# Two-layer modulated transformer with compressed-block and differential attention

A Trainium2 kernel in Tile, and a series of changes to it. Each change is traced through the code, then its result is given.

The kernel keeps 256 tokens feature-major in `xT` and runs two layers, each with attention and a squared-ReLU MLP, scaled and shifted by modulation vectors whose partial sums `ada_tile` computes piece by piece between weight loads. The projection and MLP weights arrive by DMA into `raw` tiles and are split into a high and a low part, `wH` and `wL`, and TensorE accumulates three products per weight tile into PSUM tiles of one bank each. Most projections use the four-slot pool `mmp`; the others, norms, transposes, scores and attention outputs use the four-slot pool `sdp`. ScalarE and VectorE empty those banks into SBUF and compute the softmax, and GpSimd supplies the power for the per-head norms. Ordering comes from the tracked reads and writes of tiles, from the `issue_after` edges of the `ada` loads, and from pool slots, which return once every access to a tile has finished.

## The inputs

The reference program's inputs, by name, type and shape:

~~~text
x: float32 [1, 256, 2048]
c: float32 [1, 2048]
positions: int32 [1, 256]
ada_w: float32 [2, 2048, 12288]
ada_b: float32 [2, 12288]
attn_norm_g: float32 [2, 2048]
mlp_norm_g: float32 [2, 2048]
mlp_w1: float32 [2, 2048, 8192]
mlp_w2: float32 [2, 8192, 2048]
nsa_w_in: float32 [1, 2048, 5168]
nsa_w_out: float32 [1, 2048, 2048]
nsa_q_norm: float32 [1, 128]
nsa_k_norm: float32 [1, 3, 128]
nsa_cmp_pos: float32 [1, 2, 32, 128]
nsa_cmp_w1: float32 [1, 2, 32, 128, 256]
nsa_cmp_w2: float32 [1, 2, 256, 128]
diff_w_in: float32 [1, 2048, 6144]
diff_w_out: float32 [1, 2048, 2048]
diff_q_norm: float32 [1, 128]
diff_k_norm: float32 [1, 128]
diff_lambda: float32 [1, 4, 128]
diff_sub_norm: float32 [1, 256]
~~~

## The kernel

This version passes the check below.

~~~python
import math
from contextlib import ExitStack
import numpy as np
import concourse.bacc as bacc
import concourse.bass as bass
import concourse.tile as tile
from concourse import mybir
from concourse.bass_utils import run_bass_kernel_spmd
F32 = mybir.dt.float32
F32R = mybir.dt.float32r
BF16 = mybir.dt.bfloat16
I32 = mybir.dt.int32
AF = mybir.ActivationFunctionType
ALU = mybir.AluOpType
PSUM = bass.MemoryType.PSUM
P = 128
T = 256
TT = T // P
D = 2048
KT = D // P
DFF = 8192
DEPTH = 2
HP_OFF = 0
DH = 128
HALF = DH // 2
EPS = 1e-6
THETA = 10000.0
NEG = -1e30
HEADS = 16
GROUPS = 4
CMP_BLOCK = 32
CMP_STRIDE = 16
NCMP = (T - CMP_BLOCK) // CMP_STRIDE + 1
LAM_INIT = 0.8 - 0.6 * math.exp(-0.3 * 1)
GATE_PAD = 128
WS_COLS = 3 * 512 + GATE_PAD
NVEC = 6 * KT
SM_C = 0
SM_B = SM_C + KT
SM_AG = SM_B + DEPTH * NVEC
SM_MG = SM_AG + DEPTH * KT
SM_POS = SM_MG + DEPTH * KT
SM_SUB = SM_POS + 2 * CMP_BLOCK
SM_N = SM_SUB + 2
ROW_Q, ROW_KC, ROW_KS, ROW_KW, ROW_DQ, ROW_DK, ROW_LAM = 0, 1, 2, 3, 4, 5, 6
CO_ID, CO_INV, CO_RM, CO_M0 = 0, 128, 192, 193
CO_N = CO_M0 + 288
def build(nc, a):
    with tile.TileContext(nc) as tc, ExitStack() as ctx:
        emit(ctx, tc, nc, a)
def emit(ctx, tc, nc, a):
    pool = lambda name, **kw: ctx.enter_context(tc.tile_pool(name=name, **kw))
    cst = pool("cst", bufs=1)
    xp = pool("xp", bufs=1)
    actp = pool("actp", bufs=8)
    rawp = pool("rawp", bufs=5)
    adap = pool("adap", bufs=3)
    whp = pool("whp", bufs=3)
    wlp = pool("wlp", bufs=3)
    kvp = pool("kvp", bufs=1)
    sm = pool("sm", bufs=2)
    wkp = pool("wkp", bufs=1)
    mmp = pool("mmp", bufs=4, space=PSUM)
    sdp = pool("sdp", bufs=4, space=PSUM)
    V, S, G, TE = nc.vector, nc.scalar, nc.gpsimd, nc.tensor
    def act(out, in_, func=AF.Copy, **kw):
        S.activation(out=out, in_=in_, func=func, **kw)
    def tt(out, in0, in1, op):
        V.tensor_tensor(out=out, in0=in0, in1=in1, op=op)
    def stt(out, in0, scalar, in1, op0, op1, **kw):
        V.scalar_tensor_tensor(out, in0, scalar, in1, op0=op0, op1=op1, **kw)
    def ts(out, in0, s1, s2, op0, op1=None):
        if op1 is None:
            V.tensor_scalar(out, in0, s1, None, op0=op0)
        else:
            V.tensor_scalar(out, in0, s1, s2, op0=op0, op1=op1)
    def sd(name):
        return sdp.tile([P, 512], F32, tag="sd", name=name)
    smallT = cst.tile([P, SM_N], F32, name="smallT")
    nc.scalar.dma_start(smallT, a["smallT"])
    co = cst.tile([P, CO_M0], F32, name="co")
    nc.scalar.dma_start(co, a["consts"][:, :CO_M0])
    posi = cst.tile([P, 3], I32, name="posi")
    nc.scalar.dma_start(posi, a["posT"])
    xT = xp.tile([P, KT, T], F32, name="xT")
    for q in range(4):
        nc.scalar.dma_start(xT[:, q * 4:(q + 1) * 4, :], a["xT"][:, q * 4:(q + 1) * 4, :])
    ident = co[:, CO_ID:CO_ID + P]
    ones = cst.tile([P, P], F32, name="ones")
    V.memset(ones, 1.0)
    nhalf = cst.tile([P, 8], F32, name="nhalf")
    V.memset(nhalf, -0.5)
    maskb = cst.tile([P, 288], BF16, name="maskb")
    with tc.tile_pool(name="mkp", bufs=1) as mkp:
        mk = mkp.tile([P, 288], F32, name="mk")
        nc.scalar.dma_start(mk, a["consts"][:, CO_M0:CO_N])
        V.tensor_copy(maskb, mk)
    identb = cst.tile([P, P], BF16, name="identb")
    V.tensor_copy(identb, ident)
    mask0 = maskb[:, 0:272]
    maskA = maskb[:, 272:288]
    causal = maskb[:, 0:P]
    rowmask = co[:16, CO_RM:CO_RM + 1]
    cbc = cst.tile([P, D], F32, name="cbc")
    cs = cst.tile([P, KT], F32, name="cs")
    cT = smallT[:, SM_C:SM_C + KT]
    act(cs, cT, AF.Exp, scale=-1.0)
    ts(cs, cs, 1.0, None, ALU.add)
    V.reciprocal(cs, cs)
    tt(cs, cs, cT, ALU.mult)
    for q in range(4):
        ps = sd("cps")
        for j in range(4):
            dg = sm.tile([P, P], F32, tag="dg", name="dg", bufs=1)
            ts(dg, ident, cs[:, q * 4 + j:q * 4 + j + 1], None, ALU.mult)
            TE.matmul(ps[:, j * P:(j + 1) * P], ones, dg, start=True, stop=True)
        act(cbc[:, q * 512:(q + 1) * 512], ps)
    adaacc = {}
    mod = cst.tile([P, DEPTH, 6, KT], F32, name="mod")
    bT = smallT[:, SM_B:SM_B + DEPTH * NVEC].rearrange("p (l v) -> p l v", l=DEPTH)
    last_load = [None]
    def acc_tile(l, vec):
        if (l, vec) not in adaacc:
            adaacc[l, vec] = sm.tile([P, KT, 2], F32, tag="adaacc", name="adaacc", bufs=3)
        return adaacc[l, vec]
    def ada_tile(l, vec, kt):
        e = vec * KT + kt
        for j in range(2):
            r = adap.tile([P, 1024], F32, tag="ada", name="adaraw")
            if last_load[0] is not None:
                with tc.issue_after(last_load[0]):
                    nc.sync.dma_start(r, a["adaT"][l, e, :, j * 1024:(j + 1) * 1024])
            else:
                nc.sync.dma_start(r, a["adaT"][l, e, :, j * 1024:(j + 1) * 1024])
            stt(r, r, 1.0, cbc[:, j * 1024:(j + 1) * 1024], ALU.mult, ALU.mult,
                accum_out=acc_tile(l, vec)[:, kt, j:j + 1])
    def ada_one(l, vec, kt):
        e = vec * KT + kt
        ac = acc_tile(l, vec)
        stt(mod[:, l, vec, kt:kt + 1], ac[:, kt, 0:1], bT[:, l, e:e + 1], ac[:, kt, 1:2], ALU.add, ALU.add)
    def ada_vec(l, vec):
        e = vec * KT
        m = mod[:, l, vec, :]
        tt(m, acc_tile(l, vec)[:, :, 0], acc_tile(l, vec)[:, :, 1], ALU.add)
        tt(m, m, bT[:, l, e:e + KT], ALU.add)
    ada_q = []
    for l in range(DEPTH):
        for vec in range(6):
            if (l, vec) in ((0, 0), (0, 1)):
                continue
            for kt in range(KT):
                ada_q.append((l, vec, kt))
    ada_pos = [0]
    ada_credit = [0.0]
    def ada_step(rate):
        ada_credit[0] += rate
        while ada_credit[0] >= 1.0 - 1e-9 and ada_pos[0] < len(ada_q):
            l, vec, kt = ada_q[ada_pos[0]]
            ada_tile(l, vec, kt)
            ada_pos[0] += 1
            ada_credit[0] -= 1.0
            if kt == KT - 1:
                ada_vec(l, vec)
    def ada_until(l, vec):
        while ada_pos[0] < len(ada_q) and ada_q[ada_pos[0]][:2] <= (l, vec):
            ada_credit[0] = 0.0
            ada_step(1.0)
    def split(raw, n=1024):
        with tc.high_priority(offset=HP_OFF):
            return split_(raw, n)
    def split_(raw, n=1024):
        H = whp.tile([P, 1024], F32R, tag="wh", name="wH")
        L = wlp.tile([P, 1024], F32R, tag="wl", name="wL")
        act(H[:, :n], raw[:, :n])
        tt(L[:, :n], raw[:, :n], H[:, :n].bitcast(F32), ALU.subtract)
        return H, L
    def load(src, n=1024):
        raw = rawp.tile([P, 1024], F32, tag="raw", name="raw")
        with tc.high_priority(offset=HP_OFF):
            last_load[0] = nc.sync.dma_start(raw[:, :n], src).ins
        return raw
    def act_tile(name):
        return actp.tile([P, 2, 4, T], F32R, tag="act", name=name)
    def xs_mm(ps, tiles, kt, t, H, L, off, n, first, last):
        at = tiles[kt // 4]
        xh = at[:, 0, kt % 4, t * P:(t + 1) * P]
        xl = at[:, 1, kt % 4, t * P:(t + 1) * P]
        TE.matmul(ps, xh, H[:, off:off + n], start=first, stop=False)
        TE.matmul(ps, xh, L[:, off:off + n], start=False, stop=False)
        TE.matmul(ps, xl, H[:, off:off + n], start=False, stop=last)
    def ws_mm(ps, tiles, kt, H, L, off, first, last):
        at = tiles[kt // 4]
        xh = at[:, 0, kt % 4, :]
        xl = at[:, 1, kt % 4, :]
        TE.matmul(ps, H[:, off:off + P], xh, start=first, stop=False)
        TE.matmul(ps, H[:, off:off + P], xl, start=False, stop=False)
        TE.matmul(ps, L[:, off:off + P], xh, start=False, stop=last)
    def mm_tile(name):
        return mmp.tile([P, 512], F32, tag="mm", name=name)
    def xs_group(name, srcs, tiles, rate):
        ps = [mm_tile(f"{name}{t}") for t in range(TT)]
        for u in range(4):
            for hf in range(2):
                H, L = split(load(srcs(u)[:, hf * 1024:(hf + 1) * 1024]))
                for j in range(2):
                    kt = u * 4 + hf * 2 + j
                    for t in range(TT):
                        xs_mm(ps[t], tiles, kt, t, H, L, j * 512, 512, kt == 0, kt == KT - 1)
            ada_step(rate)
        return ps
    def ws_group(name, srcs, tiles, rate):
        ps = [mm_tile(f"{name}{t}") for t in range(2)]
        for u in range(4):
            for hf in range(2):
                H, L = split(load(srcs(u)[:, hf * 1024:(hf + 1) * 1024]))
                for j in range(2):
                    kt = u * 4 + hf * 2 + j
                    for n in range(4):
                        ws_mm(ps[n // 2][:, (n % 2) * T:(n % 2 + 1) * T], tiles, kt, H, L,
                              j * 512 + n * P, kt == 0 and n % 2 == 0, kt == KT - 1 and n % 2 == 1)
            ada_step(rate)
        return ps
    class Stats:
        def __init__(self):
            self.acc = None
        def add(self, kt):
            if self.acc is None:
                self.t = wkp.tile([P, 3, T], F32, tag="PT", name="nst", bufs=2)
                self.acc = self.t[:, 0, :]
                act(self.acc, xT[:, kt, :], AF.Square)
                return
            sq = sm.tile([P, T], F32, tag="nsq", name="nsq")
            act(sq, xT[:, kt, :], AF.Square)
            tt(self.acc, self.acc, sq, ALU.add)
        def rstd(self):
            ps = sd("nps")
            TE.matmul(ps[:, :T], ones, self.acc, start=True, stop=True)
            v = self.t[:, 1, :]
            ts(v, ps[:, :T], 1.0 / D, EPS, ALU.mult, ALU.add)
            y = sm.tile([P, T], F32, tag="nsq", name="ny")
            act(y, v, AF.Ln)
            act(y, y, AF.Exp, scale=-0.5)
            u = sm.tile([P, T], F32, tag="nsq", name="nu")
            stt(u, y, -0.5, v, ALU.mult, ALU.mult)
            tt(u, u, y, ALU.mult)
            r = self.t[:, 2, :]
            stt(r, u, 1.5, y, ALU.add, ALU.mult)
            return r
    def modulate(tiles, kt, rstd, A, sh):
        t = sm.tile([P, T], F32, tag="nsq", name="nt")
        stt(t, xT[:, kt, :], A, rstd, ALU.mult, ALU.mult)
        H = tiles[kt // 4][:, 0, kt % 4, :]
        act(H, t, AF.Identity, bias=sh)
        stt(tiles[kt // 4][:, 1, kt % 4, :], t, sh, H.bitcast(F32), ALU.add, ALU.subtract)
    Amod = cst.tile([P, DEPTH, 2, KT], F32, name="Amod")
    ag = smallT[:, SM_AG:SM_AG + DEPTH * KT].rearrange("p (l k) -> p l k", l=DEPTH)
    mg = smallT[:, SM_MG:SM_MG + DEPTH * KT].rearrange("p (l k) -> p l k", l=DEPTH)
    def make_A(l, which):
        stt(Amod[:, l, which, :], mod[:, l, 1 if which == 0 else 4, :], 1.0,
            (ag if which == 0 else mg)[:, l, :], ALU.add, ALU.mult)
    st = Stats()
    for kt in range(KT):
        st.add(kt)
    rstd = st.rstd()
    inv = co[:, CO_INV:CO_INV + HALF]
    trc = cst.tile([P, 3, HALF], F32, name="trc")
    trs = cst.tile([P, 3, 2, HALF], F32, name="trs")
    def trig():
        with tc.tile_pool(name="trp", bufs=1) as tp:
            pf = tp.tile([P, 3], F32, name="pf")
            V.tensor_copy(pf, posi)
            ang = tp.tile([P, 3, HALF], F32, name="ang")
            for i in range(3):
                ts(ang[:, i, :], inv, pf[:, i:i + 1], None, ALU.mult)
            magic = 1.5 * 2.0 ** 23
            kf = tp.tile([P, 3, HALF], F32, name="kf")
            ts(kf, ang, 1.0 / (2 * math.pi), magic, ALU.mult, ALU.add)
            ts(kf, kf, magic, None, ALU.subtract)
            kh = tp.tile([P, 3, HALF], F32, name="kh")
            ts(kh, kf, 2.0 ** -11, magic, ALU.mult, ALU.add)
            ts(kh, kh, magic, 2.0 ** 11, ALU.subtract, ALU.mult)
            tt(kf, kf, kh, ALU.subtract)
            p1 = 6.28125
            p2 = float(np.float32(round((2 * math.pi - p1) * 2 ** 22) / 2 ** 22))
            p3 = float(np.float32(2 * math.pi - p1 - p2))
            for p in (p1, p2, p3):
                stt(ang, kh, -p, ang, ALU.mult, ALU.add)
                stt(ang, kf, -p, ang, ALU.mult, ALU.add)
            pi = 3.1415925
            ts(ang, ang, pi, -pi, ALU.min, ALU.max)
            act(trs[:, :, 1, :], ang, AF.Sin)
            ts(trs[:, :, 0, :], trs[:, :, 1, :], -1.0, None, ALU.mult)
            stt(ang, ang, -1.0, ang, ALU.mult, ALU.max)
            ts(ang, ang, -1.0, math.pi / 2, ALU.mult, ALU.add)
            act(trc, ang, AF.Sin)
    trig()
    def rope_table(row, lo, n, name):
        rb = sm.tile([P, 2, HALF], F32, tag="rb", name="rb", bufs=1)
        nc.scalar.dma_start(rb.rearrange("p a b -> p (a b)"),
                            a["rows"][:, row * DH:(row + 1) * DH].to_broadcast([P, DH]))
        tab = cst.tile([P, 2, 2, 2, HALF], F32, tag="tab", name=name, bufs=2)
        c, s = tab[:, 0, 0:n], tab[:, 1, 0:n]
        tt(c, trc[:, lo:lo + n].unsqueeze(2).to_broadcast([P, n, 2, HALF]),
           rb.unsqueeze(1).to_broadcast([P, n, 2, HALF]), ALU.mult)
        for hh in range(2):
            tt(s[:, :, hh, :], trs[:, lo:lo + n, hh, :],
               rb[:, 1 - hh, :].unsqueeze(1).to_broadcast([P, n, HALF]), ALU.mult)
        return (tab[:, 0].rearrange("p t h e -> p t (h e)"), tab[:, 1])
    def sumsq(src, n, name):
        ss = sm.tile([P, 4], F32, tag="ss", name=name, bufs=4)
        for h in range(n):
            jk = sm.tile([P, DH], F32, tag="jk", name="jk", bufs=1)
            act(jk[:src.shape[0], :], src[:, h, :], AF.Square, accum_out=ss[:src.shape[0], h:h + 1])
        return ss
    def rope(dst, src, tab, t, n, np_=P):
        C, Sn = tab
        t2 = sm.tile([P, 4, DH], F32, tag="t2", name="t2", bufs=1)
        tt(dst, src, C[:np_, t].unsqueeze(1).to_broadcast([np_, n, DH]), ALU.mult)
        for hh in range(2):
            tt(t2[:np_, :n, hh * HALF:(hh + 1) * HALF], src[:, :, (1 - hh) * HALF:(2 - hh) * HALF],
               Sn[:np_, t, hh].unsqueeze(1).to_broadcast([np_, n, HALF]), ALU.mult)
        tt(dst, dst, t2[:np_, :n], ALU.add)
    def k_norm_rope(src, tab, t, n, np_=P):
        ss = sumsq(src, n, "kss")
        r = sm.tile([P, 4], F32, tag="ss", name="krs", bufs=4)
        ts(r[:np_, :n], ss[:np_, :n], 1.0 / DH, EPS, ALU.mult, ALU.add)
        G.tensor_tensor(out=r[:np_, :n], in0=r[:np_, :n], in1=nhalf[:np_, :n], op=ALU.pow)
        kn = sm.tile([P, 4, DH], F32, tag="qr", name="kn")
        for h in range(n):
            act(kn[:np_, h, :], src[:, h, :], AF.Copy, scale=r[:np_, h:h + 1])
        kr = sm.tile([P, 4, DH], F32, tag="qr", name="kr")
        rope(kr[:np_, :n], kn[:np_, :n], tab, t, n, np_)
        return kr
    def q_norm_rope(src, tab, t):
        ss = sumsq(src, 4, "qss")
        qs = sm.tile([P, 2, 4], F32, tag="qs", name="qs", bufs=4)
        ts(qs[:, 0], ss, EPS * DH, None, ALU.add)
        G.tensor_tensor(out=qs[:, 0], in0=qs[:, 0], in1=nhalf[:, :4], op=ALU.pow)
        ts(qs[:, 1], qs[:, 0], -1.0, None, ALU.mult)
        qr = sm.tile([P, 4, DH], F32, tag="qr", name="qr")
        rope(qr, src, tab, t, 4)
        return qr, qs
    def transpose4(src):
        ps = sd("tps")
        for h in range(4):
            TE.transpose(ps[:, h * P:(h + 1) * P], src[:, h, :], ident)
        return ps.rearrange("p (h t) -> p h t", h=4)
    def w_out_phase(name, src, tiles, l, rate):
        stn = Stats()
        for nb in range(4):
            ps = ws_group(f"{name}{nb}_", lambda u: src[nb, u], tiles, rate)
            if nb == 0:
                ada_until(l, 2)
            for n in range(4):
                kt = nb * 4 + n
                stt(xT[:, kt, :], ps[n // 2][:, (n % 2) * T:(n % 2 + 1) * T], mod[:, l, 2, kt:kt + 1],
                    xT[:, kt, :], ALU.mult, ALU.add)
                stn.add(kt)
        return stn
    def mlp(l, stn, rates, final):
        ada_until(l, 4)
        make_A(l, 1)
        r = stn.rstd()
        h2 = [act_tile(f"h2_{l}_{i}") for i in range(4)]
        for kt in range(KT):
            modulate(h2, kt, r, Amod[:, l, 1, kt:kt + 1], mod[:, l, 3, kt:kt + 1])
        stx = Stats()
        for c in range(4):
            hid = [act_tile(f"hd_{l}_{c}_{i}") for i in range(4)]
            for nb in range(4):
                ps = ws_group(f"m1_{l}_{c}_{nb}_", lambda u: a["w1"][l, c * 4 + nb, u], h2, rates[c == 0])
                for b in range(2):
                    rl = sm.tile([P, 512], F32, tag="qr", name="rl")
                    act(rl, ps[b], AF.Relu)
                    sq = sm.tile([P, 512], F32, tag="pp", name="sq", bufs=4)
                    act(sq, rl, AF.Square)
                    kt = nb * 4 + b * 2
                    H = hid[nb][:, 0, b * 2:b * 2 + 2, :]
                    act(H, sq.rearrange("p (a t) -> p a t", a=2))
                    tt(hid[nb][:, 1, b * 2:b * 2 + 2, :], sq.rearrange("p (a t) -> p a t", a=2),
                       H.bitcast(F32), ALU.subtract)
            if c == 0:
                ada_until(l, 5)
            for nb in range(4):
                ps = ws_group(f"m2_{l}_{c}_{nb}_", lambda u: a["w2"][l, c, nb, u], hid, rates[0])
                for n in range(4):
                    kt = nb * 4 + n
                    stt(xT[:, kt, :], ps[n // 2][:, (n % 2) * T:(n % 2 + 1) * T],
                        mod[:, l, 5, kt:kt + 1], xT[:, kt, :], ALU.mult, ALU.add)
                    if c == 3 and not final:
                        stx.add(kt)
                if c == 3 and final:
                    nc.scalar.dma_start(a["out"][:, nb * 4:(nb + 1) * 4, :], xT[:, nb * 4:(nb + 1) * 4, :])
        return stx
    h = [act_tile(f"h_{i}") for i in range(4)]
    kT = kvp.tile([P, GROUPS, 528], F32, tag="kT", name="kT")
    Vt = kvp.tile([P, TT, 2, 512], F32, tag="Vt", name="Vt")
    vcmp = cst.tile([16, GROUPS, DH], F32, name="vcmp")
    gate = cst.tile([P, TT, 48], F32, name="gate")
    kcT = [actp.tile([P, GROUPS, 272], F32, tag="act", name=f"kcT{i}") for i in range(2)]
    for i in range(2):
        V.memset(kcT[i][:, :, 256:272], 0.0)
    ps_c = [[mm_tile(f"psc{i}{b}") for b in range(2)] for i in range(2)]
    ps_v = [sd(f"psv{t}") for t in range(TT)]
    ps_g = sd("psg")
    for kt in range(KT):
        ada_tile(0, 1, kt)
        ada_tile(0, 0, kt)
        ada_one(0, 1, kt)
        ada_one(0, 0, kt)
        stt(Amod[:, 0, 0, kt:kt + 1], mod[:, 0, 1, kt:kt + 1], 1.0, ag[:, 0, kt:kt + 1], ALU.add, ALU.mult)
        H, L = split(load(a["ws"][kt, :, :1024]))
        H2, L2 = split(load(a["ws"][kt, :, 1024:], WS_COLS - 1024), WS_COLS - 1024)
        modulate(h, kt, rstd, Amod[:, 0, 0, kt:kt + 1], mod[:, 0, 0, kt:kt + 1])
        f, la = kt == 0, kt == KT - 1
        for i in range(2):
            for n in range(4):
                ws_mm(ps_c[i][n // 2][:, (n % 2) * T:(n % 2 + 1) * T], h, kt, H, L, i * 512 + n * P, f and n % 2 == 0,
                      la and n % 2 == 1)
        for t in range(TT):
            xs_mm(ps_v[t], h, kt, t, H2, L2, 0, 512, f, la)
        ws_mm(ps_g[:, :T], h, kt, H2, L2, 512, f, la)
    for i in range(2):
        for b in range(2):
            act(kcT[i][:, b * 2:b * 2 + 2, 0:T], ps_c[i][b].rearrange("p (g t) -> p g t", g=2))
    for t in range(TT):
        act(Vt[:, t, 0, :], ps_v[t])
    gT = wkp.tile([P, T], F32, tag="PcT", name="gT", bufs=2)
    act(gT[:48, :], ps_g[:48, :T])
    for t in range(TT):
        ps = sd("gps")
        TE.transpose(ps[:, :48], gT[:48, t * P:(t + 1) * P], ident[:48, :48])
        act(gate[:, t, :], ps[:, :48], AF.Exp, scale=-1.0)
    ts(gate, gate, 1.0, None, ALU.add)
    V.reciprocal(gate, gate)
    tab_c = rope_table(ROW_KC, 2, 1, "tab_c")
    posE = smallT[:, SM_POS:SM_POS + 2 * CMP_BLOCK]
    w2c = wkp.tile([P, 2, 2, DH], F32, tag="qT", name="w2c", bufs=1)
    nc.scalar.dma_start(w2c, a["cw2"])
    for i in range(2):
        hp = sd("hidps")
        kv = kcT[i].rearrange("p g (n l) -> p l g n", l=CMP_STRIDE)
        for lu in range(4):
            raws = [load(a["cw1"][i, lu, :, q * 1024:(q + 1) * 1024]) for q in range(2)]
            bl = actp.tile([P, 8, 4, 16], F32, tag="act", name="bl")
            l0 = lu * 8
            n0 = l0 // CMP_STRIDE
            tt(bl, kv[:, l0 % CMP_STRIDE:l0 % CMP_STRIDE + 8, :, n0:n0 + 16],
               posE[:, i * CMP_BLOCK + l0:i * CMP_BLOCK + l0 + 8].unsqueeze(2).unsqueeze(3)
               .to_broadcast([P, 8, 4, 16]), ALU.add)
            for j in range(8):
                TE.matmul(hp[:64, :256], bl[:, j].rearrange("p g n -> p (g n)"),
                          raws[j // 4][:, j % 4 * 256:(j % 4 + 1) * 256], start=(l0 + j == 0), stop=(l0 + j == 31))
            ada_step(0.7)
        e = wkp.tile([64, 256], F32, tag="PcT", name="he", bufs=2)
        act(e, hp[:64, :256], AF.Exp, scale=-1.0)
        ts(e, e, 1.0, None, ALU.add)
        V.reciprocal(e, e)
        tt(e, hp[:64, :256], e, ALU.mult)
        tp = sd("htp")
        for f in range(2):
            TE.transpose(tp[:, f * 64:(f + 1) * 64], e[:, f * P:(f + 1) * P], ident[:64, :64])
        if i == 0:
            hT = wkp.tile([P, 2, 64], F32, tag="PcT", name="hT", bufs=2)
            V.tensor_copy(hT, tp[:, :128].rearrange("p (f n) -> p f n", f=2))
            kp = sd("kcp")
            for f in range(2):
                TE.matmul(kp[:64, :DH], hT[:, f, :], w2c[:, 0, f, :], start=(f == 0), stop=(f == 1))
            kr = k_norm_rope(kp[:64, :DH].unsqueeze(1), tab_c, 0, 1, 64)
            kq = sd("kcq")
            TE.transpose(kq[:, :64], kr[:64, 0, :], ident[:64, :64])
            V.tensor_copy(kT[:, :, 256:272], kq[:, :64].rearrange("p (g n) -> p g n", g=4))
        else:
            hT = wkp.tile([P, 2, 64], F32, tag="PcT", name="hTv", bufs=2)
            V.tensor_copy(hT, tp[:, :128].rearrange("p (f n) -> p f n", f=2))
            vp = sd("vcp")
            for g in range(4):
                for f in range(2):
                    TE.matmul(vp[:16, g * DH:(g + 1) * DH], hT[:, f, g * 16:(g + 1) * 16], w2c[:, 1, f, :],
                              start=(f == 0), stop=(f == 1))
            ts(vcmp.rearrange("p g d -> p (g d)"), vp[:16, :], rowmask, None, ALU.mult)
    tab_ks = rope_table(ROW_KS, 0, 2, "tab_ks")
    tab_kw = rope_table(ROW_KW, 0, 2, "tab_kw")
    NR = 0.8
    blocks = a["wi"]
    for bi, tab, offs in ((0, tab_ks, (128, 0)), (1, tab_kw, (272, 400))):
        ps = xs_group(f"k{bi}_", lambda u: blocks[bi, u], h, NR)
        for t in range(TT):
            kr = k_norm_rope(ps[t].rearrange("p (g d) -> p g d", g=4), tab, t, 4)
            tp = transpose4(kr)
            act(kT[:, :, offs[t]:offs[t] + P], tp)
    ps = xs_group("vw_", lambda u: blocks[2, u], h, NR)
    for t in range(TT):
        act(Vt[:, t, 1, :], ps[t])
    tab_q = rope_table(ROW_Q, 0, 2, "tab_q")
    o = []
    for g in range(GROUPS):
        ps = xs_group(f"q{g}_", lambda u: blocks[3 + g, u], h, NR)
        qT = wkp.tile([P, 4, TT, P], F32, tag="qT", name="qT", bufs=1)
        qss = []
        for t in range(TT):
            qr, qs = q_norm_rope(ps[t].rearrange("p (g d) -> p g d", g=4), tab_q, t)
            qss.append(qs)
            tp = transpose4(qr)
            act(qT[:, :, t, :], tp)
        og = act_tile(f"o_{g}")
        o.append(og)
        for r in range(4):
            hd = g * 4 + r
            kg = kT[:, g]
            Pt = []
            for t in range(TT):
                s1 = sd("sc1")
                Pm = sm.tile([P, 528], F32, tag="pp", name="Pm", bufs=4)
                mx = sm.tile([P, 3], F32, tag="mx", name="mx", bufs=4)
                su = sm.tile([P, 3], F32, tag="mx", name="su", bufs=4)
                if t == 0:
                    TE.matmul(s1[:, :272], qT[:, r, t, :], kg[:, 128:400], start=True, stop=False)
                    TE.matmul(s1[:, :272], identb, mask0, start=False, stop=True)
                    segs = ((2, s1[:, 144:272], Pm[:, 0:128]), (1, s1[:, 0:128], Pm[:, 128:256]),
                            (0, s1[:, 128:144], Pm[:, 512:528]))
                else:
                    s2 = sd("sc2")
                    TE.matmul(s1[:, :272], qT[:, r, t, :], kg[:, 0:272], start=True, stop=False)
                    TE.matmul(s1[:, 0:128], identb, causal, start=False, stop=False)
                    TE.matmul(s1[:, 256:272], identb, maskA, start=False, stop=True)
                    TE.matmul(s2[:, :256], qT[:, r, t, :], kg[:, 272:528], start=True, stop=False)
                    TE.matmul(s2[:, 128:256], identb, causal, start=False, stop=True)
                    segs = ((2, s2[:, 0:256], Pm[:, 256:512]), (1, s1[:, 0:256], Pm[:, 0:256]),
                            (0, s1[:, 256:272], Pm[:, 512:528]))
                for b, src, _ in segs:
                    V.tensor_reduce(out=mx[:, b:b + 1], in_=src, axis=mybir.AxisListType.X, op=ALU.max)
                ts(mx, mx, qss[t][:, 1, r:r + 1], None, ALU.mult)
                for b, src, dst in segs:
                    act(dst, src, AF.Exp, scale=qss[t][:, 0, r:r + 1], bias=mx[:, b:b + 1],
                        accum_out=su[:, b:b + 1])
                V.reciprocal(su, su)
                tt(su, su, gate[:, t, hd:hd + 33:16], ALU.mult)
                for b, _, dst in segs:
                    ts(dst, dst, su[:, b:b + 1], None, ALU.mult)
                Pt.append(Pm)
            PT = wkp.tile([P, 2, 384], F32, tag="PT", name="PT", bufs=2)
            PcT = wkp.tile([16, TT, P], F32, tag="PcT", name="PcT", bufs=2)
            for br in range(2):
                pp = sd("ptps")
                if br == 0:
                    srcs = (Pt[0][:, 128:256], Pt[1][:, 128:256], Pt[1][:, 0:128])
                else:
                    srcs = (Pt[0][:, 0:128], Pt[1][:, 256:384], Pt[1][:, 384:512])
                for j, s_ in enumerate(srcs):
                    TE.transpose(pp[:, j * P:(j + 1) * P], s_, ident)
                TE.transpose(pp[:16, 384:512], Pt[br][:, 512:528], ident)
                if br == 0:
                    act(PT[:, br, :], pp[:, :384])
                else:
                    V.tensor_copy(PT[:, br, :], pp[:, :384])
                V.tensor_copy(PcT[:, br, :], pp[:16, 384:512])
            ops = sd("ops")
            for br in range(2):
                TE.matmul(ops[:, 0:T], Vt[:, 0, br, g * DH:(g + 1) * DH], PT[:, br, 0:T],
                          start=(br == 0), stop=False)
                TE.matmul(ops[:, P:T], Vt[:, 1, br, g * DH:(g + 1) * DH], PT[:, br, T:384],
                          start=False, stop=False)
            TE.matmul(ops[:, 0:T], vcmp[:, g, :], PcT.rearrange("p a b -> p (a b)"), start=False, stop=True)
            act(og[:, 0, r, :], ops[:, 0:T])
            tt(og[:, 1, r, :], ops[:, 0:T], og[:, 0, r, :].bitcast(F32), ALU.subtract)
    stn = w_out_phase("nwo", a["nwo"], o, 0, NR)
    stx = mlp(0, stn, (0.3, 1.0), False)
    ada_until(1, 1)
    make_A(1, 0)
    r = stx.rstd()
    h1 = [act_tile(f"h1_{i}") for i in range(4)]
    for kt in range(KT):
        modulate(h1, kt, r, Amod[:, 1, 0, kt:kt + 1], mod[:, 1, 0, kt:kt + 1])
    tab_dq = rope_table(ROW_DQ, 0, 2, "tab_dq")
    tab_dk = rope_table(ROW_DK, 0, 2, "tab_dk")
    lamb = sm.tile([P, 4, DH], F32, tag="t2", name="lamb", bufs=1)
    nc.scalar.dma_start(lamb.rearrange("p a b -> p (a b)"),
                        a["rows"][:, ROW_LAM * DH:(ROW_LAM + 4) * DH].to_broadcast([P, 4 * DH]))
    lamt = cst.tile([P, 4], F32, name="lamt")
    lj = sm.tile([P, DH], F32, tag="jk", name="lj", bufs=1)
    for i in range(2):
        stt(lj, lamb[:, 2 * i, :], 1.0, lamb[:, 2 * i + 1, :], ALU.mult, ALU.mult,
            accum_out=lamt[:, i:i + 1])
    act(lamt[:, 0:2], lamt[:, 0:2], AF.Exp)
    tt(lamt[:, 2:3], lamt[:, 0:1], lamt[:, 1:2], ALU.subtract)
    ts(lamt[:, 3:4], lamt[:, 2:3], LAM_INIT, -1.0, ALU.add, ALU.mult)
    nlam = lamt[:, 3:4]
    subg = cst.tile([P, 2], F32, name="subg")
    ts(subg, smallT[:, SM_SUB:SM_SUB + 2], 1.0 - LAM_INIT, None, ALU.mult)
    DR = 0.75
    od = []
    for g in range(4):
        ps = xs_group(f"dv{g}_", lambda u: a["di"][g * 3, u], h1, DR)
        vd = kvp.tile([P, TT, 512], F32, tag="Vt", name="vd", bufs=1)
        for t in range(TT):
            act(vd[:, t, :], ps[t])
        kd = kvp.tile([P, 4, TT, P], F32, tag="kT", name="kd", bufs=1)
        ps = xs_group(f"dk{g}_", lambda u: a["di"][g * 3 + 1, u], h1, DR)
        for t in range(TT):
            kr = k_norm_rope(ps[t].rearrange("p (g d) -> p g d", g=4), tab_dk, t, 4)
            act(kd[:, :, t, :], transpose4(kr))
        ps = xs_group(f"dq{g}_", lambda u: a["di"][g * 3 + 2, u], h1, DR)
        qT = wkp.tile([P, 4, TT, P], F32, tag="qT", name="dqT", bufs=1)
        qss = []
        for t in range(TT):
            qr, qs = q_norm_rope(ps[t].rearrange("p (g d) -> p g d", g=4), tab_dq, t)
            qss.append(qs)
            act(qT[:, :, t, :], transpose4(qr))
        og = act_tile(f"od_{g}")
        od.append(og)
        for hh in range(2):
            aT = wkp.tile([P, 2, 384], F32, tag="PT", name="aT", bufs=2)
            aps = sd("aps")
            for t in range(TT):
                n = (t + 1) * P
                s = sd("dsc").rearrange("p (c k) -> p c k", c=2)
                for c in range(2):
                    TE.matmul(s[:, c, :n], qT[:, hh * 2 + c, t, :],
                              kd[:, hh * 2 + c].rearrange("p t k -> p (t k)")[:, :n],
                              start=True, stop=False)
                    TE.matmul(s[:, c, t * P:n], identb, causal, start=False, stop=True)
                mx = sm.tile([P, 3], F32, tag="mx", name="dmx", bufs=4)
                su = sm.tile([P, 3], F32, tag="mx", name="dsu", bufs=4)
                V.tensor_reduce(out=mx[:, 0:2], in_=s[:, :, :n], axis=mybir.AxisListType.X, op=ALU.max)
                tt(mx[:, 0:2], mx[:, 0:2], qss[t][:, 1, hh * 2:hh * 2 + 2], ALU.mult)
                Pm = sm.tile([P, 2, T], F32, tag="pp", name="dPm", bufs=4)
                for c in range(2):
                    act(Pm[:, c, :n], s[:, c, :n], AF.Exp, scale=qss[t][:, 0, hh * 2 + c:hh * 2 + c + 1],
                        bias=mx[:, c:c + 1], accum_out=su[:, c:c + 1])
                V.reciprocal(su[:, 0:2], su[:, 0:2])
                tt(su[:, 1:2], su[:, 1:2], nlam, ALU.mult)
                ts(Pm[:, 1, :n], Pm[:, 1, :n], su[:, 1:2], None, ALU.mult)
                stt(Pm[:, 0, :n], Pm[:, 0, :n], su[:, 0:1], Pm[:, 1, :n], ALU.mult, ALU.add)
                for j in range(t + 1):
                    TE.transpose(aps[:, (t + j) * P:(t + j + 1) * P], Pm[:, 0, j * P:(j + 1) * P], ident)
            V.tensor_copy(aT[:, 0, :], aps[:, :384])
            ops = sd("dops").rearrange("p (t e) -> p t e", t=2)
            TE.matmul(ops[:, 0, :], aT[:, 0, 0:P], vd[:, 0, hh * T:(hh + 1) * T], start=True, stop=True)
            for j in range(2):
                TE.matmul(ops[:, 1, :], aT[:, 0, (1 + j) * P:(2 + j) * P], vd[:, j, hh * T:(hh + 1) * T],
                          start=(j == 0), stop=(j == 1))
            ss = sm.tile([P, 4], F32, tag="ss", name="dss", bufs=4)
            on = sm.tile([P, TT, T], F32, tag="pp", name="on", bufs=4)
            for t in range(TT):
                act(on[:, t, :], ops[:, t, :], AF.Square, accum_out=ss[:, t:t + 1])
            ts(ss[:, 0:2], ss[:, 0:2], 1.0 / T, EPS, ALU.mult, ALU.add)
            G.tensor_tensor(out=ss[:, 2:4], in0=ss[:, 0:2], in1=nhalf[:, 0:2], op=ALU.pow)
            for t in range(TT):
                act(on[:, t, :], ops[:, t, :], AF.Copy, scale=ss[:, 2 + t:3 + t])
            tp = sd("otp").rearrange("p (e t) -> p e t", e=2)
            for e in range(2):
                for t in range(TT):
                    TE.transpose(tp[:, e, t * P:(t + 1) * P], on[:, t, e * P:(e + 1) * P], ident)
            for e in range(2):
                Hd = og[:, 0, hh * 2 + e, :]
                act(Hd, tp[:, e, :], AF.Copy, scale=subg[:, e:e + 1])
                stt(og[:, 1, hh * 2 + e, :], tp[:, e, :], subg[:, e:e + 1], Hd.bitcast(F32),
                    ALU.mult, ALU.subtract)
    stn = w_out_phase("dwo", a["dwo"], od, 1, DR)
    mlp(1, stn, (0.3, 1.0), True)
    ada_until(DEPTH - 1, 5)
def c_(v):
    return np.ascontiguousarray(v)
def kernel(x, c, positions, ada_w, ada_b, attn_norm_g, mlp_norm_g, mlp_w1, mlp_w2,
           nsa_w_in, nsa_w_out, nsa_q_norm, nsa_k_norm, nsa_cmp_pos, nsa_cmp_w1, nsa_cmp_w2,
           diff_w_in, diff_w_out, diff_q_norm, diff_k_norm, diff_lambda, diff_sub_norm):
    f = lambda v: np.asarray(v)
    (x, c, positions, ada_w, ada_b, attn_norm_g, mlp_norm_g, mlp_w1, mlp_w2, nsa_w_in, nsa_w_out,
     nsa_q_norm, nsa_k_norm, nsa_cmp_pos, nsa_cmp_w1, nsa_cmp_w2, diff_w_in, diff_w_out, diff_q_norm,
     diff_k_norm, diff_lambda, diff_sub_norm) = [f(v) for v in (
         x, c, positions, ada_w, ada_b, attn_norm_g, mlp_norm_g, mlp_w1, mlp_w2, nsa_w_in, nsa_w_out,
         nsa_q_norm, nsa_k_norm, nsa_cmp_pos, nsa_cmp_w1, nsa_cmp_w2, diff_w_in, diff_w_out, diff_q_norm,
         diff_k_norm, diff_lambda, diff_sub_norm)]
    def fm(v):
        return v.reshape(-1, P).T
    def units(w):
        k, n = w.shape
        return c_(w.reshape(k // 512, 4, P, n // 512, 512).transpose(3, 0, 2, 1, 4).reshape(
            n // 512, k // 512, P, 2048))
    ins = {}
    ins["xT"] = c_(x[0].T.reshape(KT, P, T).transpose(1, 0, 2))
    ins["smallT"] = c_(np.concatenate(
        [fm(c[0]), fm(ada_b.reshape(-1)), fm(attn_norm_g.reshape(-1)), fm(mlp_norm_g.reshape(-1)),
         nsa_cmp_pos[0].reshape(2 * CMP_BLOCK, DH).T, fm(diff_sub_norm[0])], axis=1))
    ins["rows"] = c_(np.concatenate(
        [nsa_q_norm[0], nsa_k_norm[0].reshape(-1), diff_q_norm[0], diff_k_norm[0],
         diff_lambda[0].reshape(-1)])[None, :])
    cpos = positions[0][np.minimum(CMP_STRIDE * (np.arange(P) % 16) + CMP_BLOCK - 1, T - 1)]
    ins["posT"] = c_(np.stack([positions[0, :P], positions[0, P:], cpos], axis=1))
    ins["adaT"] = c_(ada_w.transpose(0, 2, 1).reshape(DEPTH, NVEC, P, D))
    wi = nsa_w_in[0]
    q_, kc, vc, ks, vs, kw, vw, ga = np.split(wi, [2048, 2560, 3072, 3584, 4096, 4608, 5120], axis=1)
    ins["ws"] = c_(np.concatenate(
        [kc, vc, vs, ga, np.zeros((D, GATE_PAD - 48), np.float32)], axis=1).reshape(KT, P, WS_COLS))
    ins["wi"] = units(np.concatenate([ks, kw, vw, q_], axis=1))
    ins["nwo"] = units(nsa_w_out[0])
    dq, dk, dv = np.split(diff_w_in[0], 3, axis=1)
    ins["di"] = units(np.concatenate(
        [m[:, i * 512:(i + 1) * 512] for i in range(4) for m in (dv, dk, dq)], axis=1))
    ins["dwo"] = units(diff_w_out[0])
    ins["w1"] = c_(np.stack([units(mlp_w1[l]) for l in range(DEPTH)]))
    ins["w2"] = c_(np.stack([np.stack([units(mlp_w2[l, i * 2048:(i + 1) * 2048]) for i in range(4)])
                             for l in range(DEPTH)]))
    ins["cw1"] = c_(nsa_cmp_w1[0].reshape(2, 4, 8, DH, 256).transpose(0, 1, 3, 2, 4).reshape(2, 4, DH, 2048))
    ins["cw2"] = c_(nsa_cmp_w2[0].reshape(2, 2, P, DH).transpose(2, 0, 1, 3))
    qi = np.arange(P)
    caus = np.where(qi[None, :] <= qi[:, None], 0.0, NEG)
    def cmask(t):
        n = np.arange(16)
        tok = qi[:, None] + t * P
        m = np.where((CMP_STRIDE * n + CMP_BLOCK - 1)[None, :] <= tok, 0.0, NEG)
        m[:, NCMP] = np.where(tok[:, 0] < CMP_BLOCK - 1, 0.0, NEG)
        return m
    inv = (THETA ** (-np.arange(HALF) / HALF)).astype(np.float32)
    ins["consts"] = c_(np.concatenate(
        [np.eye(P), np.broadcast_to(inv, (P, HALF)), (np.arange(P) < NCMP)[:, None],
         caus, cmask(0), caus, cmask(1)], axis=1).astype(np.float32))
    nc = bacc.Bacc("TRN2", target_bir_lowering=False, num_devices=1)
    a = {n: nc.dram_tensor(n, list(v.shape), mybir.dt.from_np(v.dtype), kind="ExternalInput").ap()
         for n, v in ins.items()}
    a["out"] = nc.dram_tensor("out_xT", [P, KT, T], F32, kind="ExternalOutput").ap()
    build(nc, a)
    nc.finalize() if not nc.is_finalized() else None
    res = run_bass_kernel_spmd(nc, [ins], core_ids=[0])
    o = res.results[0]["out_xT"]
    return c_(np.asarray(o).transpose(1, 0, 2).reshape(D, T).T)[None]
~~~

## The check

Each version is built for the chip and then run in the instruction-level simulator with its race detector on. The run must end, and the outputs must be finite and agree with the reference within bounds. A version can fail by a data race (a PSUM bank conflict among them), a semaphore race, a deadlock, NaN or inf, wrong values, a read of memory that it has not written, or a refusal by the build. The simulator fills memory that was never written with NaN and refuses most reads of bytes that still belong to an earlier tile. Tile gives a tile its slot at its first write; tiles of one tag take their slots in the order in which the code first writes them, while other ready work may be reordered; a deadlock over slots is found when the kernel is built.

## Change 1, to the kernel above

~~~diff
--- before.py
+++ after.py
@@ -21,6 +21,8 @@
 DFF = 8192
 DEPTH = 2
 HP_OFF = 0
+PS_MM, PS_SD, PS_SC = 4, 1, 3
+NEARLY = 2
 DH = 128
 HALF = DH // 2
 EPS = 1e-6
@@ -60,8 +62,9 @@
     kvp = pool("kvp", bufs=1)
     sm = pool("sm", bufs=2)
     wkp = pool("wkp", bufs=1)
-    mmp = pool("mmp", bufs=4, space=PSUM)
-    sdp = pool("sdp", bufs=4, space=PSUM)
+    mmp = pool("mmp", bufs=PS_MM, space=PSUM)
+    sdp = pool("sdp", bufs=PS_SD, space=PSUM)
+    scp = pool("scp", bufs=PS_SC, space=PSUM) if PS_SC else sdp
     V, S, G, TE = nc.vector, nc.scalar, nc.gpsimd, nc.tensor
     def act(out, in_, func=AF.Copy, **kw):
         S.activation(out=out, in_=in_, func=func, **kw)
@@ -76,6 +79,8 @@
             V.tensor_scalar(out, in0, s1, s2, op0=op0, op1=op1)
     def sd(name):
         return sdp.tile([P, 512], F32, tag="sd", name=name)
+    def sc(name):
+        return scp.tile([P, 512], F32, tag="sc" if PS_SC else "sd", name=name)
     smallT = cst.tile([P, SM_N], F32, name="smallT")
     nc.scalar.dma_start(smallT, a["smallT"])
     co = cst.tile([P, CO_M0], F32, name="co")
@@ -208,9 +213,8 @@
                         xs_mm(ps[t], tiles, kt, t, H, L, j * 512, 512, kt == 0, kt == KT - 1)
             ada_step(rate)
         return ps
-    def ws_group(name, srcs, tiles, rate):
-        ps = [mm_tile(f"{name}{t}") for t in range(2)]
-        for u in range(4):
+    def ws_part(ps, srcs, tiles, rate, us):
+        for u in us:
             for hf in range(2):
                 H, L = split(load(srcs(u)[:, hf * 1024:(hf + 1) * 1024]))
                 for j in range(2):
@@ -219,6 +223,9 @@
                         ws_mm(ps[n // 2][:, (n % 2) * T:(n % 2 + 1) * T], tiles, kt, H, L,
                               j * 512 + n * P, kt == 0 and n % 2 == 0, kt == KT - 1 and n % 2 == 1)
             ada_step(rate)
+    def ws_group(name, srcs, tiles, rate):
+        ps = [mm_tile(f"{name}{t}") for t in range(2)]
+        ws_part(ps, srcs, tiles, rate, range(4))
         return ps
     class Stats:
         def __init__(self):
@@ -347,10 +354,16 @@
         return ps.rearrange("p (h t) -> p h t", h=4)
     def w_out_phase(name, src, tiles, l, rate):
         stn = Stats()
+        early = [[mm_tile(f"{name}{nb}_{t}") for t in range(2)] for nb in range(NEARLY)]
+        for nb in range(NEARLY):
+            ws_part(early[nb], lambda u: src[nb, u], tiles, rate, range(3))
+        ada_until(l, 2)
         for nb in range(4):
-            ps = ws_group(f"{name}{nb}_", lambda u: src[nb, u], tiles, rate)
-            if nb == 0:
-                ada_until(l, 2)
+            if nb < NEARLY:
+                ps = early[nb]
+                ws_part(ps, lambda u: src[nb, u], tiles, rate, range(3, 4))
+            else:
+                ps = ws_group(f"{name}{nb}_", lambda u: src[nb, u], tiles, rate)
             for n in range(4):
                 kt = nb * 4 + n
                 stt(xT[:, kt, :], ps[n // 2][:, (n % 2) * T:(n % 2 + 1) * T], mod[:, l, 2, kt:kt + 1],
@@ -401,7 +414,7 @@
     for i in range(2):
         V.memset(kcT[i][:, :, 256:272], 0.0)
     ps_c = [[mm_tile(f"psc{i}{b}") for b in range(2)] for i in range(2)]
-    ps_v = [sd(f"psv{t}") for t in range(TT)]
+    ps_v = [sc(f"psv{t}") for t in range(TT)]
     ps_g = sd("psg")
     for kt in range(KT):
         ada_tile(0, 1, kt)
@@ -520,7 +533,7 @@
                     segs = ((2, s1[:, 144:272], Pm[:, 0:128]), (1, s1[:, 0:128], Pm[:, 128:256]),
                             (0, s1[:, 128:144], Pm[:, 512:528]))
                 else:
-                    s2 = sd("sc2")
+                    s2 = sc("sc2")
                     TE.matmul(s1[:, :272], qT[:, r, t, :], kg[:, 0:272], start=True, stop=False)
                     TE.matmul(s1[:, 0:128], identb, causal, start=False, stop=False)
                     TE.matmul(s1[:, 256:272], identb, maskA, start=False, stop=True)
@@ -614,7 +627,7 @@
             aps = sd("aps")
             for t in range(TT):
                 n = (t + 1) * P
-                s = sd("dsc").rearrange("p (c k) -> p c k", c=2)
+                s = sc("dsc").rearrange("p (c k) -> p c k", c=2)
                 for c in range(2):
                     TE.matmul(s[:, c, :n], qT[:, hh * 2 + c, t, :],
                               kd[:, hh * 2 + c].rearrange("p t k -> p (t k)")[:, :n],
~~~

The change splits the `sd` PSUM pool into one `sd` and three `sc` buffers, moves some tiles to `sc`, and issues most of the first two blocks of `w_out_phase` early. Two things are to be checked: whether each `sd` tile is fully read before the next `sd` tile is first written, and whether the partial sums in `early` stay intact until their last `ws_part`.

One slot serves every `sd` tile. `ps_g` holds it through the `kt` loop, which writes no other `sd` tile: both `ps_v` take two of three `sc` slots and `ps_c` takes four `mm` slots. In a head, each `s1` is read by its own reductions and exponentials, `ptps` is copied into `PT` and `PcT`, and `ops` is read into `og`. `aps` stays open over both `t`, but the one PSUM tile that the code first writes between its writes is `dsc`, an `sc` tile. No write or read of an `sd` tile needs a later `sd` tile, so the slot returns each time.

`early` is four tiles in four `mm` slots, one bank each. `range(3)` covers `kt` 0 to 11 and `range(3, 4)` covers 12 to 15, with `start` only at `kt == 0 and n % 2 == 0`. The Trainium skill's page "PSUM — Partial Sum Buffer" says such a start clears written-bits in its own bank only, so the second block leaves the first block's sums alone. The next `mm` tile belongs to `nb` 2 and waits for block 0's `stt` reads, which follow `kt` 15 and `ada_until(l, 2)`.

Verdict: it passes the check.

Result: the version passed the check.

## Change 2, on top of change 1

~~~diff
--- before.py
+++ after.py
@@ -354,16 +354,10 @@
         return ps.rearrange("p (h t) -> p h t", h=4)
     def w_out_phase(name, src, tiles, l, rate):
         stn = Stats()
-        early = [[mm_tile(f"{name}{nb}_{t}") for t in range(2)] for nb in range(NEARLY)]
-        for nb in range(NEARLY):
-            ws_part(early[nb], lambda u: src[nb, u], tiles, rate, range(3))
-        ada_until(l, 2)
         for nb in range(4):
-            if nb < NEARLY:
-                ps = early[nb]
-                ws_part(ps, lambda u: src[nb, u], tiles, rate, range(3, 4))
-            else:
-                ps = ws_group(f"{name}{nb}_", lambda u: src[nb, u], tiles, rate)
+            ps = ws_group(f"{name}{nb}_", lambda u: src[nb, u], tiles, rate)
+            if nb == 0:
+                ada_until(l, 2)
             for n in range(4):
                 kt = nb * 4 + n
                 stt(xT[:, kt, :], ps[n // 2][:, (n % 2) * T:(n % 2 + 1) * T], mod[:, l, 2, kt:kt + 1],
@@ -523,7 +517,7 @@
             kg = kT[:, g]
             Pt = []
             for t in range(TT):
-                s1 = sd("sc1")
+                s1 = sc("sc1")
                 Pm = sm.tile([P, 528], F32, tag="pp", name="Pm", bufs=4)
                 mx = sm.tile([P, 3], F32, tag="mx", name="mx", bufs=4)
                 su = sm.tile([P, 3], F32, tag="mx", name="su", bufs=4)
~~~

The change returns `w_out_phase` to whole `ws_group` calls and takes `s1` from the three-buffer `sc` pool. Two things are to be checked: whether `s1` and `s2` always find `sc` slots whose earlier tiles can be released, and whether `mod[:, l, 2, :]` is written by `ada_until` before the `stt` calls in `w_out_phase` read it.

A head writes three `sc` tiles, `s1` for `t` 0 and then `s1` and `s2` for `t` 1, and `PS_SC` is 3. Their readers are `V.tensor_reduce` and the `AF.Exp` calls, which need `qss`, two of four `pp` slots and the four `mx` slots. `Pm` is released by the transposes into `ptps`. In the single `sd` slot, `ptps` is emptied into `PT` and `PcT`, then `ops` into `og`. None of these steps waits on a score tile of a later head, so each first write of `s1` or `s2` follows readers that can finish.

`ws_group` runs `ws_part` over `range(4)`, so its two `mm` tiles receive `kt` 0 to 15 before any read. At `nb == 0`, `ada_until(l, 2)` stands ahead of the `stt` loop and consumes `ada_q` through `(l, 2)`; at `kt == KT - 1`, `ada_step` calls `ada_vec`, which writes `mod[:, l, 2, :]`. In layer 0, earlier calls already give 8 × 0.7 + 28 × 0.8 = 28 credits against 16 entries. Each `stt` therefore reads a vector written earlier in the code.

Verdict: it passes the check.

Result: the version passed the check.

## Change 3, on top of change 1

~~~diff
--- before.py
+++ after.py
@@ -414,7 +414,7 @@
     for i in range(2):
         V.memset(kcT[i][:, :, 256:272], 0.0)
     ps_c = [[mm_tile(f"psc{i}{b}") for b in range(2)] for i in range(2)]
-    ps_v = [sc(f"psv{t}") for t in range(TT)]
+    ps_v = [sd(f"psv{t}") for t in range(TT)]
     ps_g = sd("psg")
     for kt in range(KT):
         ada_tile(0, 1, kt)
@@ -523,7 +523,7 @@
             kg = kT[:, g]
             Pt = []
             for t in range(TT):
-                s1 = sd("sc1")
+                s1 = sc("sc1")
                 Pm = sm.tile([P, 528], F32, tag="pp", name="Pm", bufs=4)
                 mx = sm.tile([P, 3], F32, tag="mx", name="mx", bufs=4)
                 su = sm.tile([P, 3], F32, tag="mx", name="su", bufs=4)
~~~

The change takes the two `ps_v` accumulators from the `sd` pool and the score tile `s1` from the `sc` pool. Two things are to be checked: whether three `sc` slots cover the `s1` and `s2` tiles live together, and whether the `sd` pool has a slot for every one of `ps_v` and `ps_g` that is open at once in the `kt` loop.

Each head writes `s1` for `t` 0, then `s1` and `s2` for `t` 1: three `sc` tiles on three slots. Their reductions and exponentials need no score tile of a later head, so this place holds.

`PS_SD` is 1, while `ps_v` and `ps_g` are three `sd` tiles that all accumulate from `kt` 0 to 15. At `kt` 0, `xs_mm(ps_v[t], h, kt, t, H2, L2, 0, 512, f, la)` with `t` 0 takes the slot. The same call with `t` 1 needs a slot, which returns only after `act(Vt[:, t, 0, :], ps_v[t])` has read `ps_v[0]`, and that waits for its matmuls at `kt` 15.

Other ready work cannot carry `ps_v[0]` that far. `whp` has three slots and every `kt` writes `H` and `H2`. The `ps_c` matmuls release `H`, but `H2` is also an operand for `ps_v[1]` and `ps_g`, so it stays. After `kt` 0, 1 and 2 the three slots hold three `H2` tiles, and `H` of `kt` 3 waits for one. Those tiles wait for `ps_v[1]`, it waits for `ps_v[0]`, and `ps_v[0]` waits for weights of `kt` 3 onward: the circle is closed.

Verdict: it deadlocks.

Result: the version deadlocked.

~~~text
DeadlockException: Deadlock detected!
Tile psv1_288 (needed by I-350, InstMatmult from kernel.py::193) is waiting for a slot of tag 'sd' of pool 'sdp' (bufs=1); all of that tag's slots are held by psv0_287.
Tile rb_2163 (needed by I-2164, InstDMACopy from kernel.py::306) is waiting for a slot of tag 'rb' (without tag= or offset=, a tile's tag is its name) of pool 'sm' (bufs=1); all of that tag's slots are held by rb_1541.
Tile wH_501 (needed by I-503, InstActivation from kernel.py::70) is waiting for a slot of tag 'wh' of pool 'whp' (bufs=3); all of that tag's slots are held by wH_315, wH_379, wH_443.
Tile tab_kw_1543 (needed by I-1544, InstTensorTensor from kernel.py::72) is waiting for a slot of tag 'tab' of pool 'cst' (bufs=2); all of that tag's slots are held by tab_c_1334, tab_ks_1537.
[cut]
~~~

## Change 4, on top of change 1

~~~diff
--- before.py
+++ after.py
@@ -523,7 +523,7 @@
             kg = kT[:, g]
             Pt = []
             for t in range(TT):
-                s1 = sd("sc1")
+                s1 = sc("sc1")
                 Pm = sm.tile([P, 528], F32, tag="pp", name="Pm", bufs=4)
                 mx = sm.tile([P, 3], F32, tag="mx", name="mx", bufs=4)
                 su = sm.tile([P, 3], F32, tag="mx", name="su", bufs=4)
~~~

The change takes the score tile `s1` from the `sc` pool in place of the `sd` pool. Two things are to be checked: whether the three `sc` slots serve `s1` and `s2` of successive heads without a tile waiting on a later one, and whether the one `sd` slot is freed between `ptps` and `ops` as their first writes require.

The `sc` tiles of a head are written as `s1` for `t` 0, `s1` for `t` 1 and `s2`, three tiles for three slots. Each is released by its own `V.tensor_reduce` and `AF.Exp` readers. Those need `qss`, four `mx` slots and two of four `pp` slots, and the `Pm` tiles go back after the transposes of their own head. The next head's `s1` thus waits only on earlier work. The other `sc` users, two `ps_v` before the heads and `dsc` after them, are read in the same forward order.

The `sd` slot passes through three tiles per head. `ptps` for `br` 0 is read by the copies into `PT[:, br, :]` and `PcT[:, br, :]`, which frees it for `br` 1; the same copies free that one. `ops` is written next from `PT`, `PcT`, `Vt` and `vcmp`, and is read by `act(og[:, 0, r, :], ops[:, 0:T])` and the subtraction after it. No copy out of `ptps` reads `ops`, and no reader of `ops` needs the next head's `ptps`, so every first write has a slot that comes free.

Verdict: it passes the check.

Result: the version passed the check.
